# A change to a kernel

A Trainium2 kernel in Tile. Each change is traced through the code before it is run; then its result is given, and at the end why.

## The inputs

From the reference program:

~~~python
D_MODEL = 1024
BATCH = 1
SEQ = 256
DEPTH = 2
GRID_W = 64
CTX_LEN = 256
N_HEADS = 8
N_KV_HEADS = 2
HEAD_DIM = 128
Q_PER_KV = N_HEADS // N_KV_HEADS
ROPE_THETA = 10000.0
Q_BLOCK = 128
GLA_HEADS = 4
GLA_DK = D_MODEL // 2 // GLA_HEADS
GLA_DV = D_MODEL // GLA_HEADS
GLA_RANK = 16
GLA_TAU = 16.0
GLA_CHUNK = 64
CONV_CH = D_MODEL
CONV_WIDTH = 31
D_FF = -(-8 * D_MODEL // (3 * 256)) * 256
ALPHA = (2.0 * DEPTH) ** 0.25
BETA = (8.0 * DEPTH) ** -0.25
NORM_EPS = 1e-6
ATT_Q = N_HEADS * HEAD_DIM
ATT_KV = N_KV_HEADS * HEAD_DIM
GLA_K = GLA_HEADS * GLA_DK
GLA_V = GLA_HEADS * GLA_DV
N_BRANCH = 3
MEM_SPLITS = (ATT_KV, ATT_KV, GLA_K, GLA_V, 2 * GLA_RANK)
REST_SPLITS = (ATT_Q, GLA_K, GLA_V, 2 * CONV_CH, N_BRANCH * D_MODEL)
MEM_COLS = sum(MEM_SPLITS)
IN_COLS = MEM_COLS + sum(REST_SPLITS)
HEAD_DIM_2 = 64
FOX_HEADS = 4
NSA_HEADS = 8
NSA_KV_GROUPS = 2
DIL_HEADS = 4
MIX_WIDTH = (FOX_HEADS + NSA_HEADS + DIL_HEADS) * HEAD_DIM_2
ROPE_THETA_2 = 500000.0
def setup_inputs(seed=0):
    out = dict(first_inputs(seed))
    for name, value in second_inputs(seed + 1).items():
        if name != "x":
            out[name + "_2"] = value
    return out
def setup_inputs(seed=0):
    import zlib
    import numpy as np
    out = dict(_drawn_inputs(seed))
    spreads = {}
    factors = {'ctx': 3.836,
     'c_ctx': 3.323,
     'b_ada': 3.673,
     'q_norm': 39.428,
     'k_norm': 42.207,
     'gla_w_a2': 8.0,
     'gla_b_a': 5.391,
     'gla_norm': 60.843,
     'conv_b_dw': 8.0,
     'conv_ln_g': 31.841,
     'conv_ln_b': 28.435,
     'b_nsa_gate_2': 8.0,
     'cmp_pos_k_2': 4.086,
     'conv_b_2': 4.732}
    for name, (base, spread) in spreads.items():
        noise = np.random.default_rng([zlib.crc32(name.encode()), seed]).standard_normal(out[name].shape)
        drawn = base * np.exp(spread * noise) if base else spread * noise
        out[name] = jnp.asarray(drawn.astype(out[name].dtype))
    for name, factor in factors.items():
        out[name] = (out[name] * factor).astype(out[name].dtype)
    return out
~~~

## The kernel

This version passes the check below. Parts that the changes do not touch are left out, as marked.

~~~python
import math
from contextlib import ExitStack, contextmanager
import numpy as np
import concourse.bass as bass
import concourse.tile as tile
from concourse import mybir
F32 = mybir.dt.float32
F32R = mybir.dt.float32r
BF16 = mybir.dt.bfloat16
I32 = mybir.dt.int32
U8 = mybir.dt.uint8
AF = mybir.ActivationFunctionType
ALU = mybir.AluOpType
AX = mybir.AxisListType.X
PSUM = bass.MemoryType.PSUM
D = 1024
NEG = -1e30
EPS = 1e-6
N_PROJ2 = 2844
NROPE2 = 22
def together(**groups):
    return {t: g for g, tags in groups.items() for t in tags.split()}
SHARE = {
    'com': together(b4='tm bc qT sr x', th='th tg'),
    'mix': together(k2='kg vg kgT qgT mk', ch='a2 ga kw o z', gp='G p'),
    'ff': together(z='z tm'),
    'sec': together(h2='p pt qk zh zl'),
}
BUFS = {
    'wts': dict(raw=4, hi=2, lo=2),
    'cst': dict(mod=8, vec1=2, cb2=2),
    'sml': dict(tot=4, **{f'{t}_{f}': n for t, n in (('s', 6), ('st', 2)) for f in 'n0 n1 m0 m1 g q c'.split()}, s_a=12, s_b=4),
    'com': dict(b16=2, b4=6, th=4),
    'dram': {},
    'first': dict(am=2, ab=1),
    'mix': dict(k2=5, ch=4, lgh=2, lgl=2, st=4, gp=6, AT=3, qn=3, yc=9, mem=2, rtab=4),
    'ff': dict(z=11, zz=4, fth=4, fB=2),
    'sec': dict(h2=22, proj=2, s2=4, s1=4, s1b=2, gx=2, lf=3, rp=4, vec2=2),
    'pg': dict(g=4),
    'pt': dict(t=4),
}
class Layout:
    def __init__(self):
        self.tiles, self.at = [], {}
    def add(self, name, w, nk, ncol):
        K, N = w.shape
        rows = []
        for c in range(0, N, ncol):
            row = []
            for k in range(0, K // 128, nk):
                t = w[k * 128:(k + nk) * 128, c:c + ncol]
                t = t.reshape(-1, 128, t.shape[1]).transpose(1, 0, 2)
                full = np.zeros((128, 2048), w.dtype)
                full[:, :t.shape[1] * t.shape[2]] = t.reshape(128, -1)
                row.append(len(self.tiles))
                self.tiles.append(full)
            rows.append(row)
        self.at[name] = rows
def columns(v):
    v = np.asarray(v)
    n = v.shape[0] // 128
    return v.reshape(n, 128, -1).transpose(1, 0, 2).reshape(128, -1)
def proj2_order():
    at = np.cumsum([0, 256, 256, 256, 4, 512, 128, 128, 128, 128, 128, 128, 24, 256, 256, 256])
    fq, fk, fv, ff, nq, kc, vc, ks, vs, kw, vw, ng, dq, dk, dv = [np.arange(at[i], at[i + 1]) for i in range(15)]
    pairs = nq.reshape(2, 4, 64).transpose(1, 0, 2).reshape(-1)
    return np.concatenate([pairs, kc, ks, kw, dq, dk, fq, fk, vs, vw, vc, fv, dv, ff, ng])
P2 = dict(nq=0, kc=512, ks=640, kw=768, dq=896, dk=1152, fq=1408, fk=1664, vs=1920, vw=2048, vc=2176, fv=2304,
          dv=2560, ff=2816, ng=2820)
def mix2_order():
    n = np.arange(1024)
    nsa = n[256:768].reshape(2, 4, 64).transpose(1, 0, 2).reshape(-1)
    return np.concatenate([n[:256], nsa, n[768:]])
def lay_second(inp, l):
    lay = Layout()
    w = inp['w_in_2'][l][:, proj2_order()]
    lay.add('in', w[:, :2560], 4, 512)
    lay.add('inr', w[:, 2560:], 4, 284)
    for t in 'kv':
        lay.add('c1' + t, inp[f'cmp_w1_{t}_2'][l], 8, 256)
        lay.add('c2' + t, inp[f'cmp_w2_{t}_2'][l], 2, 64)
    lay.add('out', inp['w_out_2'][l][mix2_order()], 4, 512)
    up = inp['w_up_2'][l]
    pairs = np.concatenate([up[:, :2816].reshape(1024, 11, 1, 256), up[:, 2816:].reshape(1024, 11, 1, 256)], 2)
    lay.add('up', pairs.reshape(1024, 5632), 8, 256)
    lay.add('down', inp['w_down_2'][l], 4, 512)
    pos = [inp[f'cmp_pos_{t}_2'][l].reshape(16, 128).T for t in 'kv']
    cw = np.concatenate([inp['conv_w_2'][l], inp['conv_b_2'][l][None]], 0)
    vec = np.concatenate([columns(inp['attn_pre_norm_2'][l]), columns(inp['ffn_pre_norm_2'][l])] + pos + [columns(cw.T)], 1)
    row = np.concatenate([inp['attn_post_norm_2'][l], inp['ffn_post_norm_2'][l], inp['b_forget_2'][l], inp['b_nsa_gate_2'][l]])
    return lay, vec, row
V2 = dict(an=0, fn=8, posk=16, posv=32, cw=48)
def constants():
    i, j = np.arange(128)[:, None], np.arange(128)[None, :]
    c = {}
    c['ident'] = (i == j)
    c['tri'] = (i <= j)
    c['ones'] = np.ones((128, 128))
    c['i4'] = (i % 32 == np.arange(32)[None])
    causal = np.where(j <= i, 0.0, NEG)
    c['cm0'] = np.tile(causal, (1, 4))
    c['cm1'] = np.tile(np.concatenate([np.zeros((128, 128)), causal], 1), (1, 2))
    for t in range(2):
        q, k = i + 128 * t, np.arange(128 * (t + 1))[None]
        n = 1.0 * ((q >= k) & (q - k <= 128)) + ((q >= k) & ((q - k) % 4 == 0)) + ((q >= k) & ((q - k) % 16 == 0))
        c[f'dm{t}'] = np.tile(np.where(n > 0, 8.0 * np.log(np.maximum(n, 1)), NEG), (1, 2))
    n = np.arange(16)[None]
    valid = np.concatenate([(n < 15) & (16 * n + 31 <= i + 128 * t) for t in range(2)], 1)
    c['cmpa'] = np.where(valid, 0.0, NEG)
    c['cmpm'] = valid
    c['vmask'] = np.concatenate([(i // 16 == jj + 4 * g) & (i % 16 < 15) for jj in range(4) for g in range(2)], 1)
    c['self'] = np.concatenate([np.broadcast_to(i == h, (128, 128)) for h in range(4)], 1)
    f = 500000.0 ** (-2.0 * np.arange(8, dtype=np.float32) / np.float32(16))
    c['freq'] = np.tile(np.asarray(f, np.float32)[None], (128, 1))
    at, parts, n = {}, [], 0
    for k, v in c.items():
        v = np.ascontiguousarray(np.broadcast_to(v, (128, v.shape[1])), dtype=np.float32)
        at[k] = (n, v.shape[1])
        parts.append(v)
        n += v.shape[1]
    return np.concatenate(parts, 1), at
LATER = 4000
DEPTH = 4
class Core:
    def __init__(self, tc):
        self.tc, self.nc, self.n = tc, tc.nc, 0
    def tile(self, pool, shape, dt=F32, tag=None, bufs=None):
        self.n += 1
        kind = pool.name.rstrip('0123456789')
        tag = SHARE.get(kind, {}).get(tag, tag)
        n = bufs or BUFS[kind].get(tag, 1)
        return pool.tile(list(shape), dt, name=f"{tag}_{self.n}", tag=tag, bufs=n)
    @contextmanager
    def later(self, n):
        at = self.tc.cur_priority
        self.tc.cur_priority = at + n
        yield
        self.tc.cur_priority = at + 1
    def load(self, src, at=0, n=1024):
        raw = self.tile(self.W, [128, 1024], F32, 'raw')
        self.nc.sync.dma_start(raw[:, :n], src[:, at:at + n])
        return raw
    def weights(self, src, nk, ncol):
        out = []
        per = min(nk, 1024 // ncol)
        for k in range(0, nk, per):
            n = min(per, nk - k) * ncol
            raw = self.load(src, k * ncol, n)[:, :n]
            hi = self.tile(self.W, [128, 1024], F32R, 'hi')
            lo = self.tile(self.W, [128, 1024], F32R, 'lo')
            self.nc.scalar.copy(hi[:, :n], raw)
            self.nc.vector.tensor_sub(lo[:, :n], raw, hi[:, :n].bitcast(F32))
            out += [(hi[:, j:j + ncol], lo[:, j:j + ncol]) for j in range(0, n, ncol)]
        return out
    def mm3(self, ps, a, b, first, last):
        t = self.nc.tensor
        t.matmul(ps, a[0], b[0], start=first, stop=False)
        t.matmul(ps, a[0], b[1], start=False, stop=False)
        t.matmul(ps, a[1], b[0], start=False, stop=last)
    def gemm_f(self, pss, w, X, banks=False):
        for k0 in range(0, len(w), 4):
            for m, ps in enumerate(pss):
                for k in range(k0, k0 + 4):
                    a = [p[:, m * 128:m * 128 + 128] for p in w[k]]
                    self.mm3(ps, a, X(k), k == 0 and (banks or m == 0), k == len(w) - 1 and (banks or m == len(pss) - 1))
    def gemm_t(self, pss, X, tiles, banks=True):
        for i, (k0, make) in enumerate(tiles):
            w = make()
            for t, ps in enumerate(pss):
                s = slice(t * 128, t * 128 + 128)
                for k, b in enumerate(w):
                    x = X(k0 + k)
                    self.mm3(ps, (x[0][:, s], x[1][:, s]), b, i + k == 0 and (banks or t == 0),
                             i == len(tiles) - 1 and k == len(w) - 1 and (banks or t == len(pss) - 1))
    def blocks(self, src, n, ncol):
        hs = list(range((n + 3) // 4))
        if n % 4:
            hs[-2:] = hs[:-3:-1]
        return [(4 * h, lambda h=h: self.weights(src(h), min(4, n - 4 * h), ncol)) for h in hs]
    def small(self, fam, n=8):
        return self.tile(self.S, [128, 8], F32, 's_' + fam)[:, :n]
    def rsqrt(self, v, eps, fam, n=1):
        a, b = self.small(fam, n), self.small(fam, n)
        self.nc.vector.tensor_scalar(a, v, eps, None, op0=ALU.add)
        self.nc.gpsimd.tensor_tensor(b, a, self.mhalf[:, :n], op=ALU.pow)
        return b
    def stats(self, chunks, fam):
        st = self.tile(self.S, [128, 2, 6], F32, 'st_' + fam)
        for i, c in enumerate(chunks):
            self.nc.vector.bn_stats(st[:, i], c)
        mv = self.small(fam)
        self.nc.vector.bn_aggr(mv[:, :2], st[:, :len(chunks)])
        return mv
    def square_mean(self, mv, fam):
        m2 = self.small(fam, 1)
        self.nc.vector.scalar_tensor_tensor(m2, mv[:, 0:1], mv[:, 0:1], mv[:, 1:2], op0=ALU.mult, op1=ALU.add)
        return m2
    def halves(self, x):
        return [x[:, :512], x[:, 512:]]
    def pair(self):
        t = self.tile(self.A, [128, 2, 8, 256], F32R, 'b16')
        return t[:, 0], t[:, 1]
    def row_tile(self, r, own=False):
        b = self.tile(self.P, [128, D], F32, 'fB') if own else self.tile(self.A, [128, D], F32, 'bc')
        self.nc.sync.dma_start(b, r.to_broadcast([128, D]))
        return b
    def split(self, shape, src, tag, scale=None, pool=None):
        pool = pool or self.P
        hi = self.tile(pool, shape, F32R, tag + 'h')
        lo = self.tile(pool, shape, F32R, tag + 'l')
        self.split_to(hi, lo, src, scale)
        return hi, lo
    def split_to(self, hi, lo, src, scale=None):
        if scale is None:
            self.nc.scalar.copy(hi, src)
            self.nc.vector.tensor_sub(lo, src, hi.bitcast(F32))
        else:
            self.nc.scalar.activation(hi, src, AF.Copy, scale=scale)
            self.nc.vector.scalar_tensor_tensor(lo, src, scale, hi.bitcast(F32), op0=ALU.mult, op1=ALU.subtract)
class Second(Core):
    def positions(self, pos):
        nc = self.nc
        pi = self.tile(self.S, [128, 2], I32, 'pi')
        with nc.allow_non_contiguous_dma(reason="256 positions"):
            nc.sync.dma_start(pi, pos.rearrange("o (t p) -> p (o t)", p=128))
        pf = self.tile(self.S, [128, 2], F32, 'pf')
        nc.vector.tensor_copy(pf, pi)
        ang = self.tile(self.S, [128, 2, 8], F32, 'ang')
        for t in range(2):
            nc.vector.tensor_scalar(ang[:, t], self.c('freq'), pf[:, t:t + 1], None, op0=ALU.mult)
        k = self.tile(self.S, [128, 2, 8], F32, 'angk')
        big = 1.5 * 2.0 ** 23
        nc.vector.tensor_scalar(k, ang, 1.0 / (2 * math.pi), big, op0=ALU.mult, op1=ALU.add)
        nc.vector.tensor_scalar(k, k, big, None, op0=ALU.subtract)
        rest = 2 * math.pi
        for bits in (8, 9, 10, 24):
# ... lines 237 to 242 left out
        self.cs2 = self.tile(self.S, [128, 2, 2, 8], F32, 'cs2')
        neg = self.tile(self.S, [128, 2, 8], F32, 'angn')
# ... lines 245 to 248 left out
    def consts2(self):
        nc = self.nc
        self.identb = self.tile(self.P, [128, 128], BF16, 'identb')
        nc.vector.tensor_copy(self.identb, self.ident)
        self.cmb = []
        for t in range(2):
            b = self.tile(self.P, [128, 512], BF16, f'cmb{t}')
            nc.vector.tensor_copy(b, self.c(f'cm{t}'))
            self.cmb.append(b)
    def rms_hT(self, X, g):
        nc = self.nc
        xn = [self.tile(self.A, [128, D], F32, 'tm') for _ in X]
# ... lines 261 to 272 left out
        hi, lo = self.pair()
        for kp in range(4):
            ps = self.tile(self.PT, [128, 2, 256], F32, 't')
# ... lines 276 to 283 left out
    def add_rms(self, X, make, row):
        nc = self.nc
        g = self.row_tile(row)
        ms = [self.tile(self.S, [128, 2], F32, f'ms{t}') for t in range(2)]
        y = [self.tile(self.A, [128, D], F32, 'tm') for _ in X]
# ... lines 289 to 296 left out
        def end(t):
            r = self.rsqrt(ms[t][:, 1:2], ms[t][:, 0:1], f'n{t}')
            nc.vector.scalar_tensor_tensor(X[t], y[t], r, X[t], op0=ALU.mult, op1=ALU.add)
        self.pend = {t: (lambda t=t: end(t)) for t in range(2)}
    def layer(self, l, X, W, at, vec, row):
# ... lines 302 to 304 left out
        rb = self.tile(self.P, [128, 28], F32, 'rowb')
# ... lines 306 to 308 left out
        pr = [self.tile(self.P, [128, N_PROJ2], F32, 'proj', bufs=2) for _ in range(2)]
        def proj(c):
            n = 512 if c < 5 else 284
            pss = [self.tile(self.PG, [128, 512], F32, 'g')[:, :n] for _ in range(2)]
            self.gemm_t(pss, xs, self.blocks(lambda h: src('in', c, h) if c < 5 else src('inr', 0, h), 8, n))
            for t in range(2):
                nc.scalar.copy(pr[t][:, c * 512:c * 512 + n], pss[t])
        oT = self.attend(proj, pr, v, rb, src)
        xs = lambda k: (oT[0][:, k], oT[1][:, k])
        def out(c):
            ps = [self.tile(self.PG, [128, 512], F32, 'g') for _ in range(2)]
            self.gemm_t(ps, xs, self.blocks(lambda h: src('out', c, h), 8, 512))
            return ps
# ... lines 322 to 325 left out
        for f in range(11):
            cc = []
            for half in range(2):
                w = self.weights(src('up', 2 * f + half), 8, 256)
                ps = self.tile(self.PG, [128, 2, 256], F32, 'g')
                self.gemm_f([ps[:, m] for m in range(2)], w, lambda k: (hT[0][:, k], hT[1][:, k]))
                c = self.tile(self.P, [128, 2, 256], F32, 's2')
# ... lines 333 to 339 left out
            t = self.tile(self.P, [128, 2, 256], F32, 's2')
# ... lines 341 to 347 left out
        def down(c):
            ps = [self.tile(self.PG, [128, 512], F32, 'g') for _ in range(2)]
            self.gemm_t(ps, zs, self.blocks(lambda h: src('down', c, h), 22, 512))
            return ps
        self.add_rms(X, down, row[:, D:2 * D])
    def rope(self, pr, h0, n):
        nc = self.nc
        for t in range(2):
# ... lines 356 to 359 left out
            a, b, c, d = [self.tile(self.P, [128, 14, 8], F32, 'rp')[:, :n] for _ in range(4)]
# ... lines 361 to 366 left out
    def softmax(self, ps, nh, nk, rs=None):
# ... lines 368 to 371 left out
        p = self.tile(self.P, [128, 512], F32, 'p')[:, :nh * nk].rearrange("p (h k) -> p h k", h=nh)
# ... lines 373 to 381 left out
    def transposed(self, blocks, nq=128):
        nc = self.nc
        ps = self.tile(self.PT, [128, 512], F32, 't')
        for i, b in enumerate(blocks):
            nc.tensor.transpose(ps[:, i * 128:i * 128 + 128], b, self.ident)
        o = self.tile(self.P, [128, 512], F32, 'pt')
# ... lines 388 to 394 left out
    def compress(self, t, pr, v, src):
        nc = self.nc
        col = P2[{'k': 'kc', 'v': 'vc'}[t]]
        ps = self.tile(self.PT, [128, 2, 256], F32, 't')
        for tt in range(2):
            d2 = self.tile(self.P, [128, 2, 2, 64], F32, 's1')
# ... lines 401 to 405 left out
        win = self.tile(self.P, [128, 16, 2, 16], F32, 's2')
# ... lines 407 to 415 left out
        ph = self.tile(self.PG, [128, 512], F32, 'g')[:, :256]
# ... lines 417 to 423 left out
        part = self.tile(self.P, [128, 512], F32, 's2')[:, :256]
        nc.scalar.copy(part, ph)
        pt = self.tile(self.PT, [128, 512], F32, 't')[:, :64].rearrange("p (h n) -> p h n", h=2)
        for h in range(2):
            nc.tensor.matmul(pt[:, h], part[:, h * 128:h * 128 + 128], self.c('i4'), start=True, stop=True)
        x = self.tile(self.P, [128, 2, 32], F32, 'gx')
        nc.vector.tensor_copy(x, pt)
        u = self.tile(self.P, [128, 2, 32], F32, 'gx')
# ... lines 432 to 436 left out
        w2 = self.tile(self.P, [128, 2, 64], F32, 's1b')
        nc.sync.dma_start(w2, src('c2' + t)[:, :128].rearrange("p (h d) -> p h d", h=2))
        if t == 'k':
            kp = self.tile(self.PT, [128, 512], F32, 't')[:, :16]
# ... lines 441 to 444 left out
            kT = self.tile(self.P, [128, 16], F32, 'kcT')
            nc.vector.tensor_scalar(kT, kp, 0.5, None, op0=ALU.mult)
            return kT
        else:
            rep = self.tile(self.P, [128, 2, 8, 16], F32, 's1')
# ... lines 450 to 452 left out
            vp = self.tile(self.PT, [128, 512], F32, 't')[:, :64]
            for h in range(2):
                nc.tensor.matmul(vp, rep[:, h].rearrange("p a n -> p (a n)"), w2[:, h], start=h == 0, stop=h == 1)
            vr = self.tile(self.P, [128, 64], F32, 'vr')
            nc.vector.tensor_scalar(vr, vp, 0.5, None, op0=ALU.mult)
            vc = self.tile(self.P, [128, 8, 64], F32, 's2')
# ... lines 459 to 461 left out
    def heads4(self, kind, base, t, pr, qk, crow, hi, lo):
        nc = self.nc
        nk = 128 * (t + 1)
        PS = []
        for par in range(2):
            ps = self.tile(self.PG, [128, 512], F32, 'g')[:, :2 * nk].rearrange("p (h k) -> p h k", h=2)
# ... lines 468 to 485 left out
        po = self.tile(self.PT, [128, 2, 256], F32, 't')[:, :, :128]
# ... lines 487 to 494 left out
    def nsa_scores(self, t, w, kn, gi, g, pr, qk, ga, PT_):
# ... lines 496 to 498 left out
        for a in range(t + 1):
            ps = self.tile(self.PG, [128, 512], F32, 'g').rearrange("p (h k) -> p h k", h=per)
# ... lines 501 to 509 left out
    def nsa_compressed(self, t, qk, cmp, ga, PT_):
        nc = self.nc
        sc = self.tile(self.P, [128, 8, 16], F32, 's1')
        for g in range(2):
            s = slice(64 * g, 64 * g + 64)
            ps = self.tile(self.PG, [128, 512], F32, 'g')[:, :64].rearrange("p (h n) -> p h n", h=4)
# ... lines 516 to 531 left out
    def nsa_out(self, t, pr, cmp, PT_, hi, lo):
        nc = self.nc
        yield
        po = self.tile(self.PT, [128, 4, 128], F32, 't')
# ... lines 536 to 547 left out
    def attend(self, proj, pr, v, rb, src):
        nc = self.nc
        proj(5)
        ga = self.tile(self.P, [128, 2, 8, 3], F32, 'ga')
        lf, e, z = [self.tile(self.P, [128, 2, 4], F32, 'lf') for _ in range(3)]
# ... lines 553 to 562 left out
        pc = self.tile(self.PT, [128, 512], F32, 't')[:4, :256]
# ... lines 564 to 566 left out
        crow = self.tile(self.P, [128, 256], F32, 's1')[:4]
# ... lines 568 to 570 left out
        def heads(*which):
            ps = self.tile(self.PT, [128, 2, 256], F32, 't')
# ... lines 573 to 576 left out
            o = self.tile(self.P, [128, 2, 256], F32, 'qk')
# ... lines 578 to 587 left out
        hi, lo = self.pair()
        PT_, cmp, queue = {}, {}, []
        def units(*gens, depth=DEPTH):
            for u in gens:
                next(u)
                queue.append(u)
                while len(queue) > depth:
                    next(queue.pop(0), None)
# ... lines 596 to 618 left out
HD = 128
ALPHA = (2.0 * 2) ** 0.25
def lay_first(inp, l):
# ... lines 622 to 649 left out
    return lay, np.concatenate(vec, 1), row, a2.reshape(33, 1024)
V1 = dict(sh1=0, sc1=8, sh2=16, sc2=24, cw=32, cb=280, clg=288, clb=296, gn=304)
R1 = dict(ln1_g=0, ln1_b=1024, ln2_g=2048, ln2_b=3072, q_norm=4096, k_norm=4224, g1=4352, g2=5376)
def constants1():
    i, j = np.arange(128)[:, None], np.arange(128)[None, :]
# ... lines 655 to 662 left out
    C = np.repeat(cos, 2, axis=1).reshape(2, 128, 128)
    S = (np.repeat(sin, 2, axis=1) * np.tile([-1.0, 1.0], 64)).reshape(2, 128, 128)
    rope = np.stack([C, S]).transpose(0, 2, 1, 3).reshape(2, 128, 256).astype(np.float32)
    at, parts, n = {}, [], 0
    for k, v in c.items():
        v = np.ascontiguousarray(v, dtype=np.float32)
        at[k] = (n, v.shape[1])
# ... lines 670 to 690 left out
class First(Core):
    def conditions(self, cc):
        nc = self.nc
        a = self.tile(self.C, [128, 8, 2], F32, 'cc')
        t = self.tile(self.C, [128, 8, 2], F32, 'cct')
        self.cs = self.tile(self.C, [128, 8, 32], F32, 'cs')
        nc.sync.dma_start(a, cc)
        nc.vector.memset(self.cs, 0.0)
        nc.scalar.activation(t, a, AF.Tanh, scale=0.5)
        nc.vector.scalar_tensor_tensor(t, t, 1.0, a, op0=ALU.add, op1=ALU.mult)
        nc.vector.tensor_scalar(self.cs[:, :, 0:2], t, 0.5, None, op0=ALU.mult)
    def ada(self, L, which):
        nc = self.nc
        name = ('sh1', 'sc1', 'g1', 'sh2', 'sc2', 'g2')[which]
        if name[0] == 's':
            col = self.tile(self.C, [128, 8, 2], F32, 'mod')
            setattr(L, name, col)
        else:
            col = None
        for c in range(2):
            self.ada_half(L, which, name, c, col)
            yield
    def ada_half(self, L, which, name, c, col):
        nc = self.nc
        if True:
            ps = self.tile(self.PG, [128, 512], F32, 'g')
# ... lines 717 to 722 left out
            m = self.tile(self.B, [128, 512], F32, 'am')
            nc.scalar.copy(m, ps)
            if name[0] == 's':
                pc = self.tile(self.PG, [128, 512], F32, 'g')[:, :8].rearrange("p (j s) -> p j s", s=2)
# ... lines 727 to 730 left out
            else:
                p2 = self.tile(self.PG, [128, 512], F32, 'g')[:2]
                nc.tensor.matmul(p2, self.c1('sel2'), m, start=True, stop=True)
                b = self.tile(self.B, [128, 512], F32, 'ab')[:2]
# ... lines 735 to 737 left out
    def fill(self, n):
        while n and self.rest:
            try:
                next(self.rest[0])
                n -= 1
            except StopIteration:
                self.rest.pop(0)
# ... lines 745 to 758 left out
    def finish(self, t):
        if t in self.pend:
            self.pend.pop(t)()
    def to_hT(self, xn, s, sh, sc, hi, lo, c0):
        nc = self.nc
        for kp in range(4):
            ps = self.tile(self.PT, [128, 2, 256], F32, 't')
            h = self.tile(self.A, [128, 2, 256], F32, 'th')
# ... lines 767 to 777 left out
    def rows_in(self, src, tag='tm'):
        X = [self.tile(self.A, [128, D], F32, tag) for _ in range(2)]
        for t in range(2):
            self.nc.sync.dma_start(X[t], src[t])
        return X
    def post(self, streams, make, gates, lg, lb, own=False):
        nc = self.nc
        X = [x for _, xs in streams for x in xs]
        gB = [self.row_tile(gates[st:st + 1], own) for st, _ in streams]
        sts = [self.tile(self.S, [128, 2, 6], F32, 'pst', 4) for _ in X]
        g, b = {}, {}
        def part(i, c, ps):
            s, x = slice(c * 512, c * 512 + 512), X[i]
            t = self.tile(self.A, [128, 512], F32, 'th')
            nc.vector.tensor_mul(t, ps, gB[i // 2][:, s])
            nc.vector.scalar_tensor_tensor(x[:, s], x[:, s], ALPHA, t, op0=ALU.mult, op1=ALU.add)
            nc.vector.bn_stats(sts[i][:, c], x[:, s])
# ... lines 795 to 798 left out
        def rest(i):
            if i in parts:
                parts.pop(i)()
        def end(i):
            rest(i)
            if i // 2 not in g:
                g[i // 2] = self.row_tile(lg)
                b[i // 2] = self.row_tile(lb)
            x, fam = X[i], f'm{i % 2}'
            mv = self.small(fam)
            nc.vector.bn_aggr(mv[:, :2], sts[i])
            r = self.rsqrt(mv[:, 1:2], EPS, fam)
            nc.vector.scalar_tensor_tensor(x, x, mv[:, 0:1], g[i // 2], op0=ALU.subtract, op1=ALU.mult)
            nc.vector.scalar_tensor_tensor(x, x, r, b[i // 2], op0=ALU.mult, op1=ALU.add)
        n = len(X)
        return [[(lambda f=f, i=i: f(i)) for i in range(n)] for f in (rest, end)]
    def gla_consts(self, u):
        nc = self.nc
        self.U = []
        for d in range(2):
            raw = self.load(u[d])
            r = self.tile(self.B, [128, 1024], F32R, f'U{d}')
# ... lines 821 to 823 left out
        raw = self.load(u[2])
        for d in range(2):
            r = self.tile(self.B, [128, 128], F32R, f'us{d}')
            nc.scalar.copy(r, raw[:, d * 128:d * 128 + 128])
            self.us.append(r)
        self.one = self.tile(self.B, [128, 2], F32R, 'one')
        nc.scalar.activation(self.one, self.ident[:, 0:2], AF.Identity, bias=1.0, scale=0.0)
    def gla_gates(self, a2, glrT, t):
        nc = self.nc
        ps = self.tile(self.PT, [128, 512], F32, 't')
        nc.tensor.matmul(ps, glrT[:33, t * 128:t * 128 + 128], a2[:33], start=True, stop=True)
        a = self.tile(self.P, [128, 512], F32, 'ga')
        nc.scalar.activation(a, ps, AF.Abs)
        nc.scalar.activation(a, a, AF.Exp, scale=-1.0)
        nc.scalar.activation(a, a, AF.Ln, bias=1.0)
        nc.vector.scalar_tensor_tensor(a, ps, 0.0, a, op0=ALU.min, op1=ALU.subtract)
        return self.split([128, 512], a, 'lg', 1.0 / 16.0)
    def gla_state(self, lg, kg, vg):
        nc = self.nc
        ps = self.tile(self.PT, [128, 512], F32, 't')
# ... lines 844 to 847 left out
        kw = self.tile(self.P, [128, 2, 256], F32, 'kw')
        nc.scalar.activation(kw, ps.rearrange("p (d k) -> p d k", d=2), AF.Exp)
        nc.vector.tensor_mul(kw, kw, kg[:, None, :].to_broadcast([128, 2, 256]))
        pt = self.tile(self.PT, [128, 512], F32, 't')[:, :8].rearrange("p (c n) -> p c n", n=2)
# ... lines 852 to 854 left out
        tot = self.tile(self.S, [128, 4, 2], F32, 'tot')
        nc.scalar.activation(tot, pt, AF.Exp)
        out = []
        for d in range(2):
            p = self.tile(self.PT, [128, 2, 256], F32, 't')
# ... lines 860 to 863 left out
    def decayed(self, s0, tot, d, ds):
        nc = self.nc
        s = self.tile(self.P, [128, 2, 256], F32, 'st')
        if s0 is None:
            nc.scalar.copy(s, ds)
        else:
            for h in range(2):
                nc.vector.scalar_tensor_tensor(s[:, h], s0[:, h], tot[:, 2 * d + h, 0:1], ds[:, h], op0=ALU.mult, op1=ALU.add)
        return s
    def gla_tile(self, lg, t, kT, qT, vg, S, L, sr, zg, hp):
        nc = self.nc
        ts = slice(t * 128, t * 128 + 128)
        G = []
        for h in range(2):
            k, q = kT[:, h, ts], qT[:, h, ts]
            gs = []
            for b in range(4):
                ps = self.tile(self.PT, [128, 4, 128], F32, 't')
# ... lines 882 to 893 left out
                g = self.tile(self.P, [128, 4, 128], F32, 'G')
# ... lines 895 to 907 left out
        AT = self.tile(self.P, [128, 2, 128], F32, 'AT')
        ps = self.tile(self.PT, [128, 512], F32, 't')[:, :256].rearrange("p (h n) -> p h n", h=2)
        for h in range(2):
            nc.tensor.matmul(ps[:, h], kT[:, h, ts], qT[:, h, ts], start=True, stop=True)
        nc.scalar.activation(AT, ps, AF.Copy, scale=2.0)
        for b in range(4):
            n = 2 if b < 3 else 1
            ps = self.tile(self.PT, [128, 2, 2, 128], F32, 't')
# ... lines 916 to 918 left out
            for a in range(n):
                m = self.lm[:, (2 * b + a) * 128:(2 * b + a + 1) * 128]
                nc.vector.copy_predicated(AT, m[:, None, :].to_broadcast([128, 2, 128]), ps[:, a])
        po = self.tile(self.PT, [128, 2, 256], F32, 't')
        for h in range(2):
            terms = [(G[h][3][:, 3 - 2 * d], S[d][:, h]) for d in range(2) if S[d] is not None]
            terms.append((AT[:, h], vg[:, h * 256:h * 256 + 256]))
            for i, (a, b) in enumerate(terms):
                nc.tensor.matmul(po[:, h], a, b, start=i == 0, stop=i == len(terms) - 1)
# ... lines 928 to 932 left out
        o = self.tile(self.P, [128, 512], F32, 'o')
        for h in range(2):
            nc.scalar.activation(o[:, h * 256:h * 256 + 256], po[:, h], AF.Copy, scale=r[:, h:h + 1])
        pt = self.tile(self.PT, [128, 4, 128], F32, 't')
        for j in range(4):
            nc.tensor.transpose(pt[:, j], o[:, j * 128:j * 128 + 128], self.ident)
        z = self.tile(self.P, [128, 4, 128], F32, 'z')
# ... lines 940 to 944 left out
    def qk_norm(self, ps, nh, tab, t):
        nc = self.nc
        v = ps.rearrange("p (h d) -> p h d", d=128)
        sq = self.tile(self.P, [128, 512], F32, 'qn')[:, :nh * 128].rearrange("p (h d) -> p h d", d=128)
# ... lines 949 to 953 left out
        xn = self.tile(self.P, [128, 512], F32, 'qn')[:, :nh * 128].rearrange("p (h d) -> p h d", d=128)
# ... lines 955 to 958 left out
        TC, TS = tab[1][:, t], tab[2][:, t]
        nc.vector.tensor_mul(sq, xn, TC[:, None, :].to_broadcast([128, nh, 128]))
        b = self.tile(self.P, [128, 512], F32, 'qn')[:, :nh * 128].rearrange("p (h d) -> p h d", d=128)
# ... lines 962 to 965 left out
    def tables(self, L, rope=None):
        nc = self.nc
        out = []
        for n in ('q_norm', 'k_norm'):
            g = self.tile(self.P, [128, 128], F32, f'g_{n}')
# ... lines 971 to 974 left out
            TC, TS = [self.tile(self.P, [128, 2, 128], F32, 'rtab') for _ in range(2)]
# ... lines 976 to 982 left out
    def to_T(self, src, out):
        nc = self.nc
        nh = src.shape[1]
        ps = self.tile(self.PT, [128, 4, 128], F32, 't')[:, :nh]
        for h in range(nh):
            nc.tensor.transpose(ps[:, h], src[:, h], self.ident)
        nc.scalar.copy(out, ps)
    def attention(self, qT, keys, vals, kvh, t, oT):
# ... lines 991 to 993 left out
        for h in range(4):
            ps = self.tile(self.PT, [128, 512], F32, 't')[:, :nk]
# ... lines 996 to 1000 left out
            p = self.tile(self.P, [128, 512], F32, 'p')[:, :nk]
# ... lines 1002 to 1005 left out
        po = self.tile(self.PT, [128, 4, 128], F32, 't')
        for kt in range(len(vals)):
            pp = self.tile(self.PT, [128, 4, 128], F32, 't')
            for h in range(4):
                nc.tensor.transpose(pp[:, h], Ps[h][:, kt * 128:kt * 128 + 128], self.ident)
            pt = self.tile(self.P, [128, 4, 128], F32, 'p')
# ... lines 1012 to 1018 left out
    def conv(self, L, y, o, i):
        e = self.nc.vector
        w = L.v('cw', 248).rearrange("p (c j) -> p c j", j=31)[:, i]
        with self.later(LATER):
            e.tensor_scalar(o, y[:, 0:256], w[:, 0:1], L.cb2[:, i:i + 1], op0=ALU.mult, op1=ALU.add)
            for j in range(1, 31):
                e.scalar_tensor_tensor(o, y[:, j:j + 256], w[:, j:j + 1], o, op0=ALU.mult, op1=ALU.add)
    def conv_out(self, L, co, hi, lo):
        nc = self.nc
        xn = []
        for t in range(2):
            pss = []
            for c in range(2):
                ps = self.tile(self.PT, [128, 4, 128], F32, 't')
# ... lines 1033 to 1035 left out
            n = self.tile(self.A, [128, D], F32, 'tm')
# ... lines 1037 to 1041 left out
        for kp in range(4):
            ps = self.tile(self.PT, [128, 2, 256], F32, 't')
            u = self.tile(self.P, [128, 2, 256], F32, 'qn')
            th = self.tile(self.P, [128, 2, 256], F32, 'qn')
# ... lines 1046 to 1054 left out
    def merge(self, L, name, z, hX, acc, parts=None):
        nc = self.nc
        tg = {}
        def gate(c):
            ps = self.gemm_f2(L.src('g_' + name, c), hX)
            tg[c] = self.tile(self.A, [128, 2, 256], F32, 'tg')
            nc.scalar.activation(tg[c], ps, AF.Tanh, scale=0.5)
        def out(c):
            ps = self.gemm_f2(L.src('o_' + name, c), lambda k: (z[0][:, k], z[1][:, k]))
            a, t, s = acc[0][:, 2 * c:2 * c + 2], tg.pop(c), slice(2 * c, 2 * c + 2)
            if not acc[1]:
                nc.vector.scalar_tensor_tensor(a, t, 1.0, ps, op0=ALU.add, op1=ALU.mult)
            else:
                nc.vector.scalar_tensor_tensor(t, t, 1.0, ps, op0=ALU.add, op1=ALU.mult)
                nc.vector.tensor_add(a, a, t)
            if parts:
                self.split_to(parts[0][:, s], parts[1][:, s], a, 0.5)
# ... lines 1072 to 1078 left out
    def gla_inputs(self, L, hp, hX, full):
        nc = self.nc
        pk = self.tile(self.PG, [128, 2, 256], F32, 'g')
        w = L.src('kg', hp)
        self.gemm_t([pk[:, t] for t in range(2)], hX, self.blocks(lambda h: w[:, h * 1024:], 8, 256), False)
        kg = self.tile(self.P, [128, 2, 256], F32, 'kg')
        nc.scalar.copy(kg, pk)
        pss = [self.tile(self.PG, [128, 512], F32, 'g') for _ in range(2)]
        self.gemm_t(pss, hX, self.blocks(lambda h: L.src('vg', hp, h), 8, 512))
        vg = []
        for t in range(2):
            v = self.tile(self.P, [128, 512], F32, 'vg')
# ... lines 1091 to 1094 left out
        kgT = self.tile(self.P, [128, 2, 256], F32, 'kgT')
        ps = self.tile(self.PT, [128, 2, 256], F32, 't')
# ... lines 1097 to 1101 left out
        qgT = self.tile(self.P, [128, 2, 256], F32, 'qgT')
        nc.scalar.activation(qgT, ps, AF.Copy, scale=HD ** -0.5)
        sr = self.tile(self.A, [128, 4, 256], F32, 'sr')
        for c in range(2):
            ps = self.gemm_f2(L.src('r', 2 * hp + c), hX)
            th = self.tile(self.A, [128, 2, 256], F32, 'th')
# ... lines 1108 to 1110 left out
    def gemm_f2(self, src, X):
        w = self.weights(src, 8, 256)
        ps = self.tile(self.PG, [128, 2, 256], F32, 'g')
        self.gemm_f([ps[:, m] for m in range(2)], w, X)
        return ps
    def queries(self, L, kvh, hX, tabs):
        qT = self.tile(self.A, [128, 4, 256], F32, 'qT')
        pss = [self.tile(self.PG, [128, 512], F32, 'g') for _ in range(2)]
        self.gemm_t(pss, hX, self.blocks(lambda h: L.src('q', kvh, h), 8, 512))
        for t in range(2):
            qn = self.qk_norm(pss[t], 4, tabs[0], t)
            self.to_T(qn, qT[:, :, t * 128:t * 128 + 128])
        return qT
    def gla_pair(self, L, s, hp, ins, glrT, zg):
        nc = self.nc
        kg, vg = ins[:2]
        a2 = self.tile(self.P, [128, 512], F32, 'a2')
# ... lines 1128 to 1130 left out
        if s == 0:
            f0, b0 = [self.tile(self.P, [128, 2, 256], F32, 'st') for _ in range(2)]
# ... lines 1133 to 1136 left out
        if s == 1:
            keep = self.tile(self.P, [128, 2, 256], F32, 'st')
# ... lines 1139 to 1151 left out
    def mixer_hT(self, L, s, X, keep=False):
        hi, lo = self.pair()
        xn = []
        for t in range(2):
            if s == 0:
                self.finish(t)
            xn.append(self.tile(self.A, [128, D], F32, 'tm') if keep else X[t])
            self.ln(xn[t], X[t], EPS, t)
        self.to_hT(xn, s, L.sh1, L.sc1, hi, lo, 0)
        return hi, lo
    def mixer(self, L, s, X, full=True, src=None, rope=None, hook=None, hT=None):
        nc = self.nc
        hi, lo = hT or self.mixer_hT(L, s, X)
        hX = lambda k: (hi[:, k], lo[:, k])
        tabs = self.tables(L, rope)
        if full:
            ys = []
            for c in range(4):
                ps = self.gemm_f2(L.src('glu', 2 * c + 1), hX)
                th = self.tile(self.A, [128, 2, 256], F32, 'th')
                nc.scalar.activation(th, ps, AF.Tanh, scale=0.5)
                ps = self.gemm_f2(L.src('glu', 2 * c), hX)
                for m in range(2):
                    y = self.tile(self.P, [128, 286], F32, 'yc')
# ... lines 1176 to 1180 left out
            for i, y in enumerate(ys):
                co.append(self.tile(self.P, [128, 286], F32, 'yc')[:, :256])
                self.conv(L, y, co[i], i)
        w = self.weights(L.src('glr'), 8, 32)
        ps = self.tile(self.PG, [128, 512], F32, 'g')[:32, :256]
        for k, (a, b) in enumerate(w):
            self.mm3(ps, (a, b), hX(k), k == 0, k == 7)
        glrT = self.tile(self.P, [128, 256], F32, 'glrT')
# ... lines 1189 to 1192 left out
        kT = self.tile(self.P, [128, 2, 256], F32, 'mem')
        vs = self.tile(self.P, [128, 2, 256], F32, 'mem')
        pss = [self.tile(self.PG, [128, 512], F32, 'g') for _ in range(2)]
# ... lines 1196 to 1208 left out
        acc = [self.tile(self.B, [128, 8, 256], F32, 'b8'), False]
# ... lines 1210 to 1213 left out
        if s == 0:
            m = [self.tile(self.P, [128, 2, 256], F32, 'mk') for _ in range(2)]
# ... lines 1216 to 1229 left out
        if src is not None:
            X = self.rows_in(src, 'x')
        if hook:
            hook()
        def out(c):
            ps = [self.tile(self.PG, [128, 512], F32, 'g') for _ in range(2)]
            self.gemm_t(ps, lambda k: (mh[0][0][:, k], mh[0][1][:, k]), self.blocks(lambda h: L.src('out', c, h), 8, 512))
            return ps
        return X, self.post([(s, X)], out, self.gates[L.l, 0], L.r('ln1_g', D), L.r('ln1_b', D))[1]
    def ffn(self, L, X, cn=None, src=None):
        nc = self.nc
        T = 512 if cn else 256
        if cn:
            hi, lo = [self.tile(self.A, [128, 8, 512], F32R, 'b16') for _ in range(2)]
# ... lines 1244 to 1249 left out
        for t in range(2):
            self.finish(t)
            n = self.tile(self.P, [128, D], F32, 'tm')
# ... lines 1253 to 1257 left out
        banks = lambda e: self.tile(*((self.PT, [128, 512], F32, 't') if e else (self.PG, [128, 512], F32, 'g')))
        zs = []
        for f in range(11):
# ... lines 1261 to 1271 left out
            z = self.tile(self.P, [128, 2 * T], F32, 'z')
            for i, (g, u) in enumerate(zip(*pss)):
                zz = z[:, i * 512:i * 512 + 512]
                th = self.tile(self.P, [128, 512], F32, 'fth')
# ... lines 1276 to 1280 left out
        if cn is not None:
            C = self.rows_in(src, 'x')
            streams.insert(0, (1, C))
        def down(c):
            ps = [banks(c == 0) for _ in range(T // 128)]
            parts = {}
            def Z(k):
                if k // 2 not in parts:
                    hi, lo = [self.tile(self.P, [128, 2 * T], F32R, 'zz') for _ in range(2)]
                    self.split_to(hi, lo, zs[k // 2], 0.5)
                    parts[k // 2] = hi, lo
                return [a[:, k % 2 * T:(k % 2 + 1) * T] for a in parts[k // 2]]
            self.gemm_t(ps, Z, self.blocks(lambda h: L.src('down', c, h), 22, 512))
            return ps
# ... lines 1295 to 1301 left out
    def __init__(self, l, W, at, row):
        self.l, self.W, self.at, self.row = l, W, at, row
    def src(self, name, c=0, k=0):
        return self.W[self.at[name][c][k]]
    def r(self, name, n):
        return self.row[:, R1[name]:R1[name] + n]
    def v(self, name, n):
        return self.vec[:, V1[name]:V1[name] + n]
CST1, AT1, UMAT, LMASK, ROPE = constants1()
CST2, AT2 = constants()
LAYOUT = [{}, {}]
def arrays(inp):
    f = lambda n: np.ascontiguousarray(inp[n])
    out = {'x': f('x')[0], 'ctx': f('ctx')[0], 'pos': f('positions_2'), 'cst1': CST1, 'cst2': CST2, 'u': UMAT, 'lm': LMASK, 'rope': ROPE}
    out['cc'] = np.stack([columns(inp['c'][0]), columns(inp['c_ctx'])], -1)
    for l in range(2):
        lay, vec, row, a2 = lay_first(inp, l)
        out.update({f'w1{l}': np.stack(lay.tiles), f'vec1{l}': vec, f'row1{l}': row[None], f'a2{l}': a2})
        LAYOUT[0][l] = lay.at
        lay, vec, row = lay_second(inp, l)
        out.update({f'w2{l}': np.stack(lay.tiles), f'vec2{l}': vec, f'row2{l}': row[None]})
        LAYOUT[1][l] = lay.at
    return {k: np.ascontiguousarray(v) for k, v in out.items()}
class Kernel(First, Second):
    pass
def build(tc, I, out):
    nc = tc.nc
    K = Kernel(tc)
    rows = lambda a: [a[t * 128:t * 128 + 128] for t in range(2)]
    left = lambda ends: dict(enumerate(ends))
    with ExitStack() as es:
        pool = lambda e, name, space=None: e.enter_context(tc.tile_pool(name=name, bufs=1, **({'space': space} if space else {})))
# ... lines 1334 to 1336 left out
        K.mhalf = K.tile(K.C, [128, 8], F32, 'mhalf')
        nc.vector.memset(K.mhalf, -0.5)
        K.gates = K.tile(dram, [2, 2, 2, D], F32, 'gates')
        K.memory = K.tile(dram, [2, 128, 2, 256], F32, 'memory')
        K.ends = K.tile(dram, [2, 2, 128, 2, 256], F32, 'ends')
        ctx1 = K.tile(dram, [256, D], F32, 'ctx1')
        ct = K.tile(K.C, list(CST1.shape), F32, 'cst1')
# ... lines 1344 to 1348 left out
        for l in range(2):
            L = Layer1(l, I[f'w1{l}'], LAYOUT[0][l], I[f'row1{l}'])
            L.a2 = I[f'a2{l}']
            L.vec = K.tile(K.C, [128, I[f'vec1{l}'].shape[1]], F32, 'vec1')
            nc.sync.dma_start(L.vec, I[f'vec1{l}'])
            L.cb2 = K.tile(K.C, [128, 8], F32, 'cb2')
            nc.vector.tensor_scalar(L.cb2, L.v('cb', 8), 2.0, None, op0=ALU.mult)
            Ls.append(L)
        with ExitStack() as e1:
            K.B = pool(e1, 'first')
            K.lm = K.tile(K.B, [128, 896], U8, 'lm')
# ... lines 1360 to 1366 left out
            def context():
                cn.extend(K.rows_in(rows(ctx1)))
                for t, c in enumerate(cn):
                    K.ln(c, c, EPS, t)
            for l, L in enumerate(Ls):
                with ExitStack() as e2:
                    K.P = pool(e2, f'mix{l}')
                    if l == 0:
                        C, ends = K.mixer(L, 1, C, src=rows(I['ctx']),
# ... lines 1376 to 1396 left out
        with ExitStack() as e1:
            K.P = pool(e1, 'sec0')
            K.vec2 = []
            for l in range(2):
                K.vec2.append(K.tile(K.P, list(I[f'vec2{l}'].shape), F32, 'vec2'))
                nc.sync.dma_start(K.vec2[l], I[f'vec2{l}'])
            c2 = K.tile(K.P, list(CST2.shape), F32, 'cst2')
# ... lines 1404 to 1412 left out
def kernel(**inputs):
    import concourse.bacc as bacc
    from concourse.bass_utils import run_bass_kernel_spmd
    nc = bacc.Bacc("TRN2", target_bir_lowering=False, num_devices=1)
    ins = {f"in_{k}_dram": v for k, v in arrays({k: np.asarray(v) for k, v in inputs.items()}).items()}
    I = {k[3:-5]: nc.dram_tensor(k, v.shape, mybir.dt.from_np(v.dtype), kind="ExternalInput").ap() for k, v in ins.items()}
    out = nc.dram_tensor("out_0_dram", (256, D), F32, kind="ExternalOutput").ap()
    with tile.TileContext(nc, schedule_with_timeline_sim=True) as tc:
        build(tc, I, out)
    r = run_bass_kernel_spmd(nc, [ins], core_ids=[0])
    return r.results[0]["out_0_dram"].reshape(1, 256, D)
~~~

## The check

Each version is built for the chip and then run in the instruction-level simulator with its race detector on. The run must end, and the outputs must be finite and agree with the reference within bounds. A version can fail by a data race, a semaphore race, a deadlock, NaN or inf, wrong values, a read of memory that it has not written, or a refusal by the build. The simulator fills memory that was never written with NaN and refuses most reads of bytes that still belong to an earlier tile. Tile gives a tile its slot at its first write; tiles of one tag take their slots in the order in which the code first writes them, while other ready work may be reordered; a deadlock over slots is found when the kernel is built.

## Change 1, to the kernel above

~~~diff
--- before.py
+++ after.py
@@ -33,7 +33,7 @@
     'com': dict(b16=2, b4=6, th=4),
     'dram': {},
     'first': dict(am=2, ab=1),
-    'mix': dict(k2=5, ch=4, lgh=2, lgl=2, st=4, gp=6, AT=3, qn=3, yc=9, mem=2, rtab=4),
+    'mix': dict(k2=5, ch=4, lgh=2, lgl=2, st=4, gp=7, AT=3, qn=3, yc=9, mem=2, rtab=4),
     'ff': dict(z=11, zz=4, fth=4, fB=2),
     'sec': dict(h2=22, proj=2, s2=4, s1=4, s1b=2, gx=2, lf=3, rp=4, vec2=2),
     'pg': dict(g=4),
~~~

### Trace

1. The one hunk changes `gp=6` to `gp=7` in `BUFS['mix']`. `SHARE['mix']` maps `G p` to `gp`, so the tag gains one slot in pools `mix0` and `mix1`. No PSUM pool, explicit semaphore, shape or index is edited.

2. Who gets the new slot? `Core.tile` does `tag = SHARE.get(kind, {}).get(tag, tag)` and `n = bufs or BUFS[kind].get(tag, 1)`. With pool name `mix0`, `rstrip` gives `mix`, so each `G` and `p` call now asks for 7. The printed callers are `[128, 4, 128]` and `[128, 512]` F32, each 2048 bytes per partition. All callers in this pool pass the same count, because none gives `bufs`. The `p` in `softmax` belongs to pool `sec`, whose table has no `gp`, and stays at one slot through its own tag.

3. Rotation, `gla_tile`: `for h in range(2)` by `for b in range(4)` makes 8 requests. Starting with all seven slots free, G requests 0 to 6 can each take one, request 6 now a free one instead of an old one, and request 7 must reuse a freed slot. Is a G still needed then? `G[h][3][:, 3 - 2 * d]` is read at the end for both heads, and the b loop after `AT` reads in left-out lines 916 to 918. With six slots the same tile-order requests were already satisfiable; one more free slot removes a wait and adds no required release. The reuse wait is made by Tile from the accesses of the earlier tile, so the eighth tile cannot overwrite a live one.

4. Rotation, `attention`: four `p` tiles hold `Ps`, then one `pt` per `kt` in `for kt in range(len(vals))`. Four plus one live need five slots; with seven, up to three `pt` slots can be in flight. Lines 1012 to 1018 are left out, but they issue through Tile tiles. Can the extra overlap outrun PSUM? `pp` comes from `PT` with `t=4`, unchanged, and those slots carry their own releases. No cycle follows from a larger free pool here.

5. Does a reordering touch untracked memory? The new slot is an ordinary pool address. The DRAM tiles `gates`, `memory`, `ends` and `ctx1` are tiles too, so their accesses are tracked. Each G and p is a new tile whose own producer writes it; the elided writes are not visible, but the diff does not alter them.

6. Space is the real question: 2048 more bytes in `mix`. Live pools are wts, com, cst, sml, first and mix. wts: 4+2+2 slots of 4096 = 32768. com: `b16` 2×16384, `b4` 6×4096, `th` 4×2048 = 65536. first: `lm` 896, U 8192, us 1024, one 32, `am` 4096, `ab` 2048, `b8` 8192 = 24480.

7. mix after the change: `k2` 10240, `ch` 8192, `lgh` and `lgl` 8192, `st` 8192, `gp` 14336, `AT` 3072, `qn` 6144, `yc` 9×1152 = 10368 (1144 rounded up to 32), `mem` 4096, `rtab` 4096, two `g_` tables 1024, `glrT` 1024. The sum is 78976.

8. sml: seven families of 6×32 plus four of 2×64 give 1856; `s_a`, `s_b`, `tot`, `pst` give 896; the second network's few small tiles bring it to about 3.2 KB.

9. Total: 32768 + 65536 + 24480 + 78976 + 4256 + 3200 = 209216, plus `cst1`. The Trainium skill's SBUF page gives about 208 KiB usable. That leaves about 3600 bytes, or some 900 columns, for `cst1`. Its columns are in left-out lines 655 to 662. Printed uses are `ident` (128 columns) and `sel2` (2 columns, from `p2` on two partitions). U, masks and rope tables are separate inputs. So the known uses need about 520 bytes.

10. Cross-check: the ff pool is `z` 11×4096, `zz` 4×4096, `fth` 4×2048, `fB` 2×4096 = 77824 when T is 512. That passes already beside the same outer pools if `first` is still open there; the new mix exceeds it by 1152 bytes. The margin is thin and `cst1` is not fully seen, so a refusal stays possible but is not shown.

11. Weighing: race, semaphore and stale-read suspicions close on Tile's tracked slots; deadlock is not made likelier by an extra slot. The riskiest access is the first write to the seventh `gp` slot, covered by `n = bufs or BUFS[kind].get(tag, 1)` and the sum in step 9. The forecast is a pass, with lack of space as the chief alternative.

Verdict before the run: it passes the check (chance of passing: 80 in 100).

### Result

The version passed the check.

## Why change 1 passed

A near version deadlocked:

~~~text
DeadlockException: Deadlock detected!
Tile ab_1372_7741 (needed by I-7742, InstDMACopy from kernel.py::735) is waiting for a slot of tag 'ab' of pool 'first' (bufs=1); all of that tag's slots are held by ab_1364_7716.
Tile st_1092_6470 (needed by I-6471, InstTensorScalarPtr from kernel.py::871) is waiting for a slot of tag 'st' of pool 'mix0' (bufs=3); all of that tag's slots are held by st_1077_6413, st_1078_6414, st_1085_6442.
Tile qn_1217_6991 (needed by I-6992, InstTensorTensor from kernel.py::963) is waiting for a slot of tag 'qn' of pool 'mix0' (bufs=3); all of that tag's slots are held by qn_1205_6958, qn_1212_6979, qn_1216_6988.
[cut]
~~~

From that version to this one:

~~~diff
--- before.py
+++ after.py
@@ -34,5 +34,5 @@
     'dram': {},
     'first': dict(am=2, ab=1),
-    'mix': dict(k2=5, ch=4, lgh=2, lgl=2, st=3, gp=8, AT=3, qn=3, yc=9, mem=2, rtab=4),
+    'mix': dict(k2=5, ch=4, lgh=2, lgl=2, st=4, gp=7, AT=3, qn=3, yc=9, mem=2, rtab=4),
     'ff': dict(z=11, zz=4, fth=4, fB=2),
     'sec': dict(h2=22, proj=2, s2=4, s1=4, s1b=2, gx=2, lf=3, rp=4, vec2=2),
~~~

The change gives the shared `G p` tag one more 2048-byte slot and lowers no count. The extra slot adds no required release, and `st=4` stays.

That entry on the same line is the fragile one. The near version has `gp=8` but `st=3` and deadlocks: `st_1092_6470` waits while `st_1077_6413`, `st_1078_6414` and `st_1085_6442` hold every slot. The numbering fits the code. `f0, b0` are two consecutive `st` tiles. Each `gla_state` makes six tiles (`ps`, `kw`, `pt`, `tot`, two `p`), and `decayed` makes one more, so 1078, 1085 and 1092 lie seven apart. The fourth state is likely the second `decayed` result. The two start states and the first result likely stay held for the later `S[d][:, h]` reads in `gla_tile`. The body of `gla_pair` is partly left out.

The deciding rule, from the message and `BUFS[kind].get(tag, 1)`, is that simultaneously held tiles of a tag may not exceed its slots. `ab` and `qn` have the same counts in the passing version, so their waits are likely consequences; the message is cut and does not say.

Space does not separate the versions: `st` plus `gp` take 22528 bytes in both.

On a chip. No chip run of this version is shown, and a pass in the simulator leaves that open.

The trace in hindsight. Step 3 decided it: one more free slot "adds no required release".

Step 2 is false: softmax's `p` "stays at one slot through its own tag". `SHARE['sec']` maps `p` to `h2`, and `h2=22`, so it shares 22 slots. The verdict is unaffected.

The sums recount: `mix` is 78976, `ff` 77824, the difference 1152, the total 209216, the remainder about 3600.

Step 9 rested on left-out lines for the width of `cst1` and for where `ident` comes from; step 4 leaned on the left-out rest of `attention`, and step 3 on left-out `G` readers. The result settles the space doubt of steps 9 and 10 and the slot order of steps 3 and 4. The trace counted `st` only as bytes, in step 7, and never the `st` tiles held together, the point on which the near version failed.

To carry over. When slot counts in a pool table change, count for each lowered tag the tiles that are held together before the first release, because spare slots of another tag cannot replace them. For a raised tag, check the space and that its count is the same at every caller.
